# A change to a kernel

A Trainium2 kernel in Tile for eight cores. Each change is traced through the code before it is run; then its result is given, and at the end why.

## The inputs

From the reference program:

~~~python
D_MODEL = 2048
BATCH = 1
SEQ = 512
DEPTH = 1
CHUNK = 128
GM_WIDTH = D_MODEL // 4
GM_HEAD_DIM = 128
GM_HEADS = GM_WIDTH // GM_HEAD_DIM
ATT_WIDTH = D_MODEL // 4
ATT_HEAD_DIM = 64
ATT_HEADS = ATT_WIDTH // ATT_HEAD_DIM
ATT_KV_HEADS = ATT_HEADS // 4
KV_WIDTH = ATT_KV_HEADS * ATT_HEAD_DIM
WINDOW = 128
SSM_WIDTH = D_MODEL // 2
SSM_HEAD_DIM = 64
SSM_HEADS = SSM_WIDTH // SSM_HEAD_DIM
SSM_GROUPS = 2
SSM_STATE = 128
CONV_WIDTH = 4
BC_WIDTH = SSM_GROUPS * SSM_STATE
CONV_CH = SSM_WIDTH + 2 * BC_WIDTH
MIX_WIDTH = GM_WIDTH + ATT_WIDTH + SSM_WIDTH
IN_SIZES = (GM_WIDTH, GM_WIDTH, ATT_WIDTH, KV_WIDTH, KV_WIDTH, SSM_WIDTH, CONV_CH, SSM_HEADS)
IN_WIDTH = 2 * GM_WIDTH + ATT_WIDTH + 2 * KV_WIDTH + SSM_WIDTH + CONV_CH + SSM_HEADS
D_FF = 4 * D_MODEL
NEG_INF = -1e30
EPS = 1e-6
kernel_name = 'hybrid_gmlp_swa_ssd_parallel_heads'
_drawn_inputs = setup_float32
def setup_float32(seed: int = 0) -> dict:
    key = jax.random.key(0)
    ks = jax.random.split(key, 26)
    L, D = DEPTH, D_MODEL
    def nrm(k, shape, scale):
        return jax.random.normal(k, shape, jnp.float32) * scale
    dt0 = jnp.exp(jax.random.uniform(ks[15], (L, SSM_HEADS), jnp.float32, np.log(1e-3), np.log(1e-1)))
    return {
        'x': nrm(ks[0], (BATCH, SEQ, D), 1.0),
        'c': nrm(ks[1], (BATCH, D), 1.0),
        'ada_w': nrm(ks[2], (L, D, 6 * D), 0.5 * D ** -0.5),
        'ada_b': nrm(ks[3], (L, 6 * D), 0.02),
        'norm1_g': 1.0 + nrm(ks[4], (L, D), 0.05),
        'w_in': nrm(ks[5], (L, D, IN_WIDTH), D ** -0.5),
        'gm_ln_g': 1.0 + nrm(ks[6], (L, GM_HEADS, GM_HEAD_DIM), 0.05),
        'gm_ln_b': nrm(ks[7], (L, GM_HEADS, GM_HEAD_DIM), 0.02),
        'gm_ws': nrm(ks[8], (L, GM_HEADS, CHUNK, CHUNK), CHUNK ** -0.5),
        'gm_bs': 1.0 + nrm(ks[9], (L, GM_HEADS, CHUNK), 0.05),
        'gm_norm_g': 1.0 + nrm(ks[10], (L, GM_WIDTH), 0.05),
        'attn_sinks': nrm(ks[11], (L, ATT_HEADS), 0.5),
        'attn_norm_g': 1.0 + nrm(ks[12], (L, ATT_WIDTH), 0.05),
        'conv_w': nrm(ks[13], (L, CONV_WIDTH, CONV_CH), CONV_WIDTH ** -0.5),
        'conv_b': nrm(ks[14], (L, CONV_CH), 0.02),
        'dt_bias': dt0 + jnp.log(-jnp.expm1(-dt0)),
        'a_log': jnp.log(jax.random.uniform(ks[16], (L, SSM_HEADS), jnp.float32, 1.0, 16.0)),
        'd_skip': 1.0 + nrm(ks[17], (L, SSM_HEADS), 0.1),
        'ssm_norm_g': 1.0 + nrm(ks[18], (L, SSM_WIDTH), 0.05),
        'w_out': nrm(ks[19], (L, MIX_WIDTH, D), MIX_WIDTH ** -0.5),
        'norm2_g': 1.0 + nrm(ks[20], (L, D), 0.05),
        'w_mlp1': nrm(ks[21], (L, D, D_FF), D ** -0.5),
        'w_mlp2': nrm(ks[22], (L, D_FF, D), D_FF ** -0.5),
        'final_norm_g': 1.0 + nrm(ks[23], (D,), 0.05),
    }
def setup_float32(seed=0):
    import zlib
    import numpy as np
    out = dict(_drawn_inputs(seed))
    spreads = {}
    factors = {'norm1_g': 3.137,
     'gm_ln_g': 104.527,
     'gm_ln_b': 200.0,
     'gm_bs': 74.667,
     'gm_norm_g': 7.046,
     'attn_sinks': 31.707,
     'attn_norm_g': 8.0,
     'conv_b': 8.0,
     'd_skip': 116.938,
     'ssm_norm_g': 5.164,
     'norm2_g': 5.097}
    for name, (base, spread) in spreads.items():
        noise = np.random.default_rng([zlib.crc32(name.encode()), seed]).standard_normal(out[name].shape)
        drawn = base * np.exp(spread * noise) if base else spread * noise
        out[name] = __import__('jax').numpy.asarray(drawn.astype(out[name].dtype))
    for name, factor in factors.items():
        out[name] = (out[name] * factor).astype(out[name].dtype)
    return out
def setup_inputs():
    return {k: jnp.asarray(v).astype(jnp.bfloat16) for k, v in setup_float32(0).items()}
~~~

## The kernel

This version passes the check below. Parts that the changes do not touch are left out, as marked.

~~~python
from concourse import mybir
import concourse.bass as bass
from concourse.masks import make_identity
BF = mybir.dt.bfloat16
F32 = mybir.dt.float32
ALU = mybir.AluOpType
ACTF = mybir.ActivationFunctionType
AX = mybir.AxisListType
CORES8 = ("core_a", "core_b", "hbm")
D = 2048
T = 512
NCH = 4
PAY2 = 128 + 4
PAY3 = 256 + 2
PAY5 = 128 + 1
OFF_U, OFF_V, OFF_Q, OFF_K, OFF_VA, OFF_Z, OFF_X = 0, 512, 1024, 1536, 1664, 1792, 2816
OFF_B = OFF_X + 1024
OFF_C = OFF_B + 256
OFF_DT = OFF_X + 1536
def input_shard_spec():
    return {
        "c": (None, CORES8),
        "ada_w": (None, CORES8, None),
        "gm_ln_g": (None, ("core_a", "core_b"), "hbm"),
        "gm_ln_b": (None, ("core_a", "core_b"), "hbm"),
        "gm_ws": (None, ("core_a", "core_b"), None, None),
        "gm_bs": (None, ("core_a", "core_b"), None),
        "gm_norm_g": (None, CORES8),
        "attn_norm_g": (None, CORES8),
        "attn_sinks": (None, CORES8),
        "dt_bias": (None, CORES8),
        "a_log": (None, CORES8),
# ... lines 33 to 40 left out
def kernel(tc, ins, outs):
    nc = tc.nc
    V, S, P, PE = nc.vector, nc.scalar, nc.gpsimd, nc.tensor
    G8 = [list(range(8))]
    out_ap = outs[0]
    ins = {k: v[tuple(slice(None) for _ in v.shape)] for k, v in ins.items()}
    spid = nc.sync.partition_id()
    gpid = nc.gpsimd.partition_id()
    vpid = nc.vector.partition_id()
# ... lines 50 to 55 left out
    ):
        _n = [0]
        def pt(shape, dt, name):
            return perm.tile(shape, dt, name=name)
        def acc(dt=F32):
            return psa.tile([128, 512] if dt == F32 else [128, 1024], dt, name="acc", tag="acc")
        def mps(dt=F32):
            return psm.tile([128, 512] if dt == F32 else [128, 1024], dt, name="mps", tag="mps")
        pools = {"cur": tmp, "tmp": tmp}
        WO_TAGS = {"rsm", "xssq", "xrs", "s4", "r4", "rb"}
        SYNC = mybir.DependencyInfo(mybir.DependencyClass.Sync, mybir.DependencyReason.DATA)
        def tt(shape, dt, name, bufs=2):
            pool = tmp if name in WO_TAGS else pools["cur"]
            return pool.tile(shape, dt, name=name, tag=name, bufs=bufs)
        chain = []
        def load(out, in_, after=None):
            d = nc.sync.dma_start(out=out, in_=in_)
            if after is not None:
                tc.add_manual_dep(d.ins, after.ins.name, SYNC, reason="exchange first")
            if len(chain) >= 2:
                tc.add_manual_dep(d.ins, chain[-2].ins.name, SYNC, reason="bounded loads")
            chain.append(d)
            return d
        crow = pt([2, 128], BF, "crow")
        nc.sync.dma_start(out=crow[:], in_=ins["c"][0].rearrange("(r p) -> r p", p=128))
        xr = r0.tile([128, 4, D], BF, name="xr", offset=16384)
        for t in range(4):
            nc.sync.dma_start(out=xr[:, t], in_=ins["x"][0, t * 128:(t + 1) * 128, :])
        adaw = ins["ada_w"][0].rearrange("(k p) n -> p k n", p=128)
        ada1 = r0.tile([128, 2, 4096], BF, name="ada1", offset=0)
        for k in range(2):
            nc.sync.dma_start(out=ada1[:, k], in_=adaw[:, k, 0:4096])
        modr = pt([128, 8, 32], F32, "modr")
        modr2 = pt([128, 8, 64], F32, "modr2")
        e1r = pt([128, 8, T], BF, "e1r")
        e2r = [pt([128, 8, 2 * PAY2], F32, f"e2r{c}") for c in range(2)]
        e3r = [pt([128, 8, PAY3], F32, f"e3r{c}") for c in range(2)]
        w2a = pt([128, 8, 1024], BF, "w2a")
        wo = pt([128, 16, 256], BF, "wo")
        ph1_cm = tc.sbuf_pool(name="ph1", bufs=1)
        ph1 = ph1_cm.__enter__()
        tmp1_cm = tc.sbuf_pool(name="tmp1", bufs=2)
        pools["cur"] = tmp1_cm.__enter__()
        ident = pt([128, 128], BF, "ident")
        make_identity(nc, ident[:])
        RT = ph1.tile([128, 128], BF, name="RT")
        V.memset(RT[:], 0.0)
        P.dma_start(out=RT[0:16], in_=ins["norm1_g"][0].rearrange("(r p) -> r p", p=128))
        P.dma_start(out=RT[16:112], in_=ins["ada_b"][0].rearrange("(r p) -> r p", p=128))
        RT2 = ph1.tile([16, 128], BF, name="RT2")
# ... lines 106 to 111 left out
        def wtile(name):
            return ph1.tile([128, 16, 128], BF, name=name)
        wUQ, wV, wX, wZ, wX1 = [wtile(n) for n in ("wUQ", "wV", "wX", "wZ", "wX1")]
        wdt = ph1.tile([128, 16, 2], BF, name="wdt")
        P.memset(wX1[:, :, 64:128], 0.0)
        vx = (spid // 2) * 128 + (1 - spid % 2) * 64
        half = (spid // 2) % 2
        nc.sync.dma_start(out=wX1[:, :, 0:64], in_=win[:, :, bass.ds(half * 256 + (spid // 4) * 128 + (spid % 2) * 64 + OFF_B, 64)])
        nc.sync.dma_start(out=wX1[:, :, bass.ds((spid % 2) * 32 + 64, 32)], in_=win[:, :, bass.ds(half * 128 + (spid // 4) * 64 + (spid % 2) * 32 + OFF_K, 32)])
        hv = ph1.tile([128, 3, 2], BF, name="hv")
        sinkb = ph1.tile([128, 1], BF, name="sinkb")
        RT3 = ph1.tile([8, 128], BF, name="RT3")
        V.memset(RT3[:], 0.0)
        wsr = ph1.tile([128, 128], BF, name="wsr")
        lbr = ph1.tile([1, 128], BF, name="lbr")
        V.memset(lbr[:], 0.0)
        bsr = ph1.tile([1, 128], BF, name="bsr")
        fgr = pt([128, 256], BF, "fgr")
        nc.sync.dma_start(out=hv[:, 0], in_=ins["dt_bias"].to_broadcast([128, 2]))
        nc.sync.dma_start(out=hv[:, 1], in_=ins["a_log"].to_broadcast([128, 2]))
        cneg = pt([128, 8], F32, "cneg")
        V.memset(cneg[:], -0.5)
# ... lines 134 to 138 left out
        V.memset(onec[:], 1.0)
        onesb = pt([128, 128], BF, "onesb")
        V.memset(onesb[:], 1.0)
        selg = pt([128, 2], BF, "selg")
        V.memset(selg[:], 0.0)
        V.memset(selg[0:64, 0:1], 1.0)
        V.memset(selg[64:128, 1:2], 1.0)
        amask = ph1.tile([128, 260], BF, name="amask")
        V.memset(amask[:], 0.0)
        dmask = ph1.tile([128, 4, 128], BF, name="dmask")
# ... lines 149 to 153 left out
        def rsqrt(out, ssq, n, eps, w):
            m = tt([128, 8], F32, "rsm")
            V.tensor_scalar(out=m[:, 0:w], in0=ssq, scalar1=1.0 / n, scalar2=eps, op0=ALU.mult, op1=ALU.add)
            P.tensor_tensor(out=out, in0=m[:, 0:w], in1=cneg[:, 0:w], op=ALU.pow)
        EN = mybir.EngineType
        man = tc.manual_schedule(engines={EN.PE, EN.DVE, EN.Activation, EN.Pool})
        man.__enter__()
        pc = mps(BF)
        PE.transpose(pc[:, 0:2], crow[:], ident[0:2, 0:2])
        cact = pt([128, 2], BF, "cact")
        cth = pt([128, 2], F32, "cth")
        S.activation(cth[:], pc[:, 0:2], ACTF.Tanh, scale=0.5)
        cT = pt([128, 2], F32, "cT")
        S.activation(cT[:], pc[:, 0:2], ACTF.Copy, scale=0.5)
        V.scalar_tensor_tensor(out=cact[:], in0=cth[:], scalar=1.0, in1=cT[:], op0=ALU.add, op1=ALU.mult)
        hT = ph1.tile([128, 16, T], BF, name="hT")
        modp1 = pt([128, 32], F32, "modp1")
        mk0 = pt([128, 32], F32, "mk0")
        pm1 = [None]
        def x_stats(t):
            ssq = tt([128, 1], F32, "xssq", 4)
            jv = tt([128, 16, 128], BF, "mx")[:].rearrange("p a b -> p (a b)")
            if t == 1:
                V.scalar_tensor_tensor(out=jv, in0=xr[:, t], scalar=1.0, in1=xr[:, t], op0=ALU.mult, op1=ALU.mult, accum_out=ssq[:])
            else:
                S.activation(jv, xr[:, t], ACTF.Square, accum_out=ssq[:])
            return ssq
        def x_rstd(ssq):
            rs = tt([128, 1], F32, "xrs", 4)
            rsqrt(rs[:], ssq[:], D, 1e-6, 1)
            return rs
        def x_scale(t, rs):
            V.tensor_scalar(out=xr[:, t], in0=xr[:, t], scalar1=rs[:], scalar2=None, op0=ALU.mult)
        def x_transpose(t):
            for half in range(2):
                px = mps(BF)
                for i in range(8):
                    k = half * 8 + i
                    PE.transpose(px[:, i * 128:(i + 1) * 128], xr[:, t, k * 128:(k + 1) * 128], ident[:])
                dst = hT[:, half * 8:half * 8 + 8, t * 128:(t + 1) * 128]
                srcv = px[:].rearrange("p (k q) -> p k q", q=128)
                if half == 0:
                    V.tensor_copy(dst, srcv)
                else:
                    S.copy(dst, srcv)
        def ada_first(k):
            if k == 0:
                pm1[0] = acc()
            pm = pm1[0]
            for j in range(32):
                PE.matmul(pm[:, k * 32 + j:k * 32 + j + 1], lhsT=ada1[:, k, j * 128:(j + 1) * 128], rhs=cact[:, k:k + 1], start=True, stop=True)
            if k == 0:
                V.tensor_copy(mk0[:], pm[:, 0:32])
                return None
            return V.tensor_add(modp1[:], mk0[:], pm[:, 32:64])
# ... lines 209 to 226 left out
        RTT = pt([128, 128], F32, "RTT")
# ... lines 228 to 234 left out
        RTH = pt([128, 16], F32, "RTH")
        V.tensor_copy(RTH[:, 4:8], RTT2[:, 4:8])
        V.tensor_scalar(out=RTH[:, 0:4], in0=RTT2[:, 0:4], scalar1=0.5, scalar2=None, op0=ALU.mult)
        V.tensor_scalar(out=RTH[:, 8:9], in0=RTT2[:, 8:9], scalar1=0.5, scalar2=None, op0=ALU.mult)
        pwm = acc()
# ... lines 240 to 243 left out
        def gather(dst, src, sem):
            inc = cc.remote_dma_broadcast_einops(dst[:], src[:], remote_sem=cc.sems[sem], repeat="R p f -> S p R f")
            cc.wait_inc(cc.sems[sem], inc, acquire=[dst[:]])
        gather(modr, modp1, 0)
        dgw = ph1.tile([128, 9, 128], BF, name="dgw")
# ... lines 249 to 268 left out
        for q in range(2):
            ad = r0.tile([128, 2, 4096], BF, name=f"adq{q}", offset=16384 * q)
# ... lines 271 to 274 left out
        xo = ph1.tile([128, 4, 256], BF, name="xo")
# ... lines 276 to 279 left out
        def single(shape, dt, name):
            return ph1.tile(shape, dt, name=name)
        def silu(dst, src, **kw):
            S.activation(dst, src, ACTF.Silu, **kw)
        def ck(c):
            return slice(c * 128, (c + 1) * 128)
# ... lines 286 to 295 left out
        V.tensor_reduce(out=mod1[:], in_=modr[:].rearrange("p r f -> p f r"), axis=AX.X, op=ALU.add)
        V.tensor_add(mod1[:], mod1[:], RTT[:, 16:48])
        G1 = pt([128, 16], F32, "G1")
        V.scalar_tensor_tensor(out=G1[:], in0=mod1[:, 16:32], scalar=1.0, in1=RTT[:, 0:16], op0=ALU.add, op1=ALU.mult)
# ... lines 300 to 305 left out
        def proj_T(w, p=None, ks=range(16)):
            if p is None:
                p = acc()
            for k in ks:
                PE.matmul(p[:], lhsT=w[:, k], rhs=hT[:, k], start=(k == 0), stop=(k == 15))
            return p
        def proj_tok(w, p, cs):
            for c in cs:
                for k in range(16):
                    PE.matmul(p[:, ck(c)], lhsT=hT[:, k, ck(c)], rhs=w[:, k], start=(k == 0), stop=(k == 15))
# ... lines 316 to 323 left out
        def dt_part(cs):
            for c in cs:
                for k in range(16):
                    PE.matmul(pdt[:, 2 * c:2 * c + 2], lhsT=hT[:, k, ck(c)], rhs=wdt[:, k], start=(k == 0), stop=(k == 15))
# ... lines 328 to 337 left out
        V.tensor_tensor(out=dtp[:], in0=pdt[:, 0:8].rearrange("p (c h) -> p c h", h=2), in1=hv[:, 0].unsqueeze(1).to_broadcast([128, 4, 2]), op=ALU.add)
        ax = single([128, 4, 2], F32, "ax")
        V.tensor_scalar(out=ax[:], in0=dtp[:], scalar1=-1.0, scalar2=None, op0=ALU.mult)
        V.tensor_tensor(out=ax[:], in0=ax[:], in1=dtp[:], op=ALU.min)
# ... lines 342 to 348 left out
        V.scalar_tensor_tensor(out=dt[:], in0=dtp[:], scalar=0.0, in1=ax[:], op0=ALU.max, op1=ALU.add)
        da = single([128, 4, 2], F32, "da")
        V.scalar_tensor_tensor(out=da[:], in0=dt[:], scalar=-1.0, in1=arep[:].unsqueeze(1).to_broadcast([128, 4, 2]), op0=ALU.mult, op1=ALU.mult)
# ... lines 352 to 362 left out
        V.tensor_scalar(out=nacs[:], in0=pcs[:, 0:8], scalar1=-1.0, scalar2=None, op0=ALU.mult)
# ... lines 364 to 378 left out
        def decays(b):
            par = pars[b]
            S.activation(cdec[:, 4 * b:4 * b + 4], par[:].rearrange("p (a b) -> p a b", a=4)[:, :, 127], ACTF.Exp)
            for i in range(4):
                g = 4 * b + i
                S.activation(Db[:, g], par[:, i * 128:(i + 1) * 128], ACTF.Exp, bias=nacs[:, g:g + 1])
# ... lines 385 to 390 left out
        V.scalar_tensor_tensor(out=xs[:].rearrange("p c h q -> p (c h q)"), in0=xth[:], scalar=1.0, in1=pxs[:], op0=ALU.add, op1=ALU.mult)
# ... lines 392 to 395 left out
        V.tensor_tensor(out=xdt[:], in0=xsv, in1=dt[:].rearrange("p a b -> p (a b)").unsqueeze(2).to_broadcast([128, 8, 64]), op=ALU.mult)
# ... lines 397 to 415 left out
        L = single([128, 8, 128], BF, "L")
        def make_L(b):
            V.tensor_tensor(out=L[:, 4 * b:4 * b + 4].rearrange("p (c h) l -> p c h l", h=2), in0=pcb[:, b * 256:(b + 1) * 256].rearrange("p (c l) -> p c l", c=2).unsqueeze(2).to_broadcast([128, 2, 2, 128]), in1=Db[:, 4 * b:4 * b + 4].rearrange("p (c h) l -> p c h l", h=2), op=ALU.mult)
        xd2 = single([128, 6, 64], BF, "xd2")
        V.tensor_tensor(out=xd2[:], in0=xdt[:, 0:6], in1=Db[:, 0:6, 127:128].to_broadcast([128, 6, 64]), op=ALU.mult)
# ... lines 421 to 424 left out
        V.tensor_tensor(out=wsT[:], in0=pr[:, 128:256], in1=trif[:], op=ALU.mult)
# ... lines 426 to 452 left out
        py = mps()
# ... lines 454 to 465 left out
        V.tensor_tensor(out=y[:].rearrange("p (c h) q -> p c h q", h=2), in0=xs[:], in1=hv[:, 2].unsqueeze(1).unsqueeze(3).to_broadcast([128, 4, 2, 64]), op=ALU.mult)
        V.tensor_tensor(out=y[:], in0=y[:], in1=py[:].rearrange("p (g q) -> p g q", g=8), op=ALU.add)
        modp2 = pt([128, 64], F32, "modp2")
        def ada_rest(q):
            ad = ads[q]
            pm = mps()
            for j in range(32):
                for k in range(2):
                    PE.matmul(pm[:, j:j + 1], lhsT=ad[:, k, j * 128:(j + 1) * 128], rhs=cact[:, k:k + 1], start=(k == 0), stop=(k == 1))
            S.copy(modp2[:, q * 32:(q + 1) * 32], pm[:, 0:32])
# ... lines 476 to 487 left out
        def gate_stats(h):
            for c in (2 * h, 2 * h + 1):
                st6 = tt([128, 6], F32, "st6")
                V.bn_stats(out=st6[:], in_=v2[:, c])
                V.bn_aggr(out=mv[:, c], in_=st6[:])
            rsqrt(rv4[:, 2 * h:2 * h + 2], mv[:, 2 * h:2 * h + 2, 1], 1.0, 1e-5, 2)
        def attn_out(h):
            po = mps()
            for c in (2 * h, 2 * h + 1):
                for b in range(J0[c] // 128, 2):
                    PE.matmul(po[:, (c % 2) * 128:(c % 2 + 1) * 128], lhsT=bv[:, c - 1 + b, 64:192], rhs=pTs[h][:, (c % 2) * 256 + b * 128:(c % 2) * 256 + (b + 1) * 128], start=(b == J0[c] // 128), stop=(b == 1))
            S.copy(ga[64:128, 2 * h:2 * h + 2], po[64:128, 0:256].rearrange("p (c t) -> p c t", c=2))
        vns = single([128, NCH, 128], BF, "vns")
        def gate_norm(h):
            for c in (2 * h, 2 * h + 1):
                V.tensor_scalar(out=vns[:, c], in0=v2[:, c], scalar1=mv[:, c, 0:1], scalar2=rv4[:, c:c + 1], op0=ALU.subtract, op1=ALU.mult)
        def gate(h):
            cs = slice(2 * h, 2 * h + 2)
            pg = mps()
            for c in (2 * h, 2 * h + 1):
                PE.matmul(pg[:, (c % 2) * 128:(c % 2 + 1) * 128], lhsT=vns[:, c], rhs=wsT[:], start=True, stop=True)
            V.scalar_tensor_tensor(out=gt[0:64, cs], in0=pg[0:64, 0:256].rearrange("p (c t) -> p c t", c=2), scalar=RTT3[0:64, 4:5], in1=gconst[0:64].unsqueeze(1).to_broadcast([64, 2, 128]), op0=ALU.mult, op1=ALU.add)
            V.tensor_tensor(out=ga[0:64, cs], in0=gt[0:64, cs], in1=u2[0:64, h * 256:(h + 1) * 256].rearrange("p (c t) -> p c t", c=2), op=ALU.mult)
        sqs = {}
        def ga_sq(h):
            sq = sqs[h] = tt([128, 2, 128], BF, "sq")
            V.tensor_tensor(out=sq[:], in0=ga[:, 2 * h:2 * h + 2], in1=ga[:, 2 * h:2 * h + 2], op=ALU.mult)
            pv = payp[h][:].rearrange("p (c w) -> p c w", c=2)
            V.tensor_scalar(out=pv[:, :, 64:128].bitcast(BF), in0=ga[:, 2 * h:2 * h + 2], scalar1=RTT3[:, 2:3], scalar2=None, op0=ALU.mult)
        def ga_pay(h):
            pv = payp[h][:].rearrange("p (c w) -> p c w", c=2)
            pst = mps()
            for c in range(2):
                PE.matmul(pst[:, 2 * c:2 * c + 2], lhsT=sqs[h][:, c], rhs=selg[:], start=True, stop=True)
            V.tensor_copy(pv[:, :, 128:130], pst[:, 0:4].rearrange("p (c s) -> p c s", c=2))
        def z_silu(h):
            cs = slice(2 * h, 2 * h + 2)
            silu(zs[:, cs], pZs[h][:, 0:256].rearrange("p (c f) -> p c f", c=2))
        def z_mul(h):
            cs = slice(2 * h, 2 * h + 2)
            V.tensor_tensor(out=yb[:, cs], in0=yv[:, cs], in1=zs[:, cs], op=ALU.mult)
        def z_pay(h):
            pyt = mps(BF)
            for c in range(2):
                PE.transpose(pyt[:, c * 128:(c + 1) * 128], yb[:, 2 * h + c], ident[:])
            pv = payp[h][:].rearrange("p (c w) -> p c w", c=2)
            for c in (2 * h, 2 * h + 1):
                yj = tt([128, 128], BF, "yj")
                S.activation(yj[:], yb[:, c], ACTF.Square, accum_out=yss[:, c:c + 1])
            V.tensor_scalar(out=pv[:, :, 0:64].bitcast(BF), in0=pyt[:, 0:256].rearrange("p (c f) -> p c f", c=2), scalar1=RTT3[:, 3:4], scalar2=None, op0=ALU.mult)
            return V.tensor_tensor(out=pv[:, :, 130:132], in0=gsel[:].unsqueeze(1).to_broadcast([128, 2, 2]), in1=yss[:, 2 * h:2 * h + 2].unsqueeze(2).to_broadcast([128, 2, 2]), op=ALU.mult)
        v2 = single([128, NCH, 128], F32, "v2")
        pZs = [None, None]
        def proj_pair(w, p, c):
            for k in range(16):
                PE.matmul(p[:, (c % 2) * 128:(c % 2 + 1) * 128], lhsT=hT[:, k, ck(c)], rhs=w[:, k], start=(k == 0), stop=(k == 15))
        def v_pair(h):
            pV = acc()
            proj_pair(wV, pV, 2 * h)
            proj_pair(wV, pV, 2 * h + 1)
            S.activation(v2[:, 2 * h:2 * h + 2].rearrange("p a b -> p (a b)"), pV[:, 0:256], ACTF.Gelu_apprx_tanh)
        v_pair(0)
        prw = mps()
        PE.matmul(prw[0:1, 0:128], lhsT=onec[:], rhs=wsT[:], start=True, stop=True)
        rw = single([1, 128], BF, "rw")
        V.tensor_copy(rw[:], prw[0:1, 0:128])
        S.activation(u2[:], uq[0:64], ACTF.Gelu_apprx_tanh)
        v_pair(1)
        warm2 = single([128, 1], F32, "warm2")
# ... lines 557 to 559 left out
        for h in range(2):
            ppt = mps(BF)
            lo = J0[2 * h]
            for c in (2 * h, 2 * h + 1):
                for b in range(J0[c] // 128, 2):
                    PE.transpose(ppt[:, (c % 2) * 256 + b * 128:(c % 2) * 256 + (b + 1) * 128], prob[:, c, b * 128:(b + 1) * 128], ident[:])
            pT = single([128, 512], BF, f"pT{h}")
            V.tensor_copy(pT[:, lo:512], ppt[:, lo:512])
            pTs.append(pT)
        gate_norm(0)
        pyo = mps()
        for c in range(1, NCH):
            for h in range(2):
                PE.matmul(pyo[:, (c - 1) * 128:c * 128], lhsT=sel[0:64, 2 + h, ck(c)], rhs=Sb[:, c - 1, h], start=(h == 0), stop=(h == 1))
        pgc = mps()
        PE.matmul(pgc[:, 0:128], lhsT=lbr[:], rhs=rw[:], start=True, stop=False)
        PE.matmul(pgc[:, 0:128], lhsT=onesb[0:1, :], rhs=bsr[:], start=False, stop=True)
        gconst = single([128, 128], F32, "gconst")
        V.tensor_copy(gconst[:], pgc[:, 0:128])
        yo = single([128, 6, 64], F32, "yo")
        V.tensor_tensor(out=yo[:], in0=pyo[:, 0:384].rearrange("p (g q) -> p g q", g=6), in1=eacs[:].rearrange("p a b -> p (a b)")[:, 2:8].unsqueeze(2).to_broadcast([128, 6, 64]), op=ALU.mult)
        V.tensor_tensor(out=y[:, 2:8], in0=y[:, 2:8], in1=yo[:], op=ALU.add)
        pZs[0] = acc()
        proj_pair(wZ, pZs[0], 0)
        proj_pair(wZ, pZs[0], 1)
# ... lines 585 to 594 left out
        gate_norm(1)
        pZs[1] = acc()
        proj_pair(wZ, pZs[1], 2)
        attn_out(1)
# ... lines 599 to 602 left out
        warm3 = pt([128, 1], F32, "warm3")
        S.activation(warm3[:], epst[:], ACTF.Sqrt)
        z_mul(1)
        ada_rest(1)
# ... lines 607 to 610 left out
        w1h = [r0.tile([128, 8, 1024], BF, name=f"w1{kh}", offset=16384 * kh) for kh in range(2)]
        w1v = ins["w_mlp1"][0].rearrange("(k p) n -> p k n", p=128)
        for n, (kh, q) in enumerate(((0, 0), (0, 1), (1, 0), (1, 1), (0, 2), (1, 2), (0, 3), (1, 3))):
            load(w1h[kh][:, :, 256 * q:256 * (q + 1)], w1v[:, 8 * kh:8 * kh + 8, 256 * q:256 * (q + 1)], after=e2i if n == 2 else None)
        w2v = ins["w_mlp2"][0].rearrange("(k p) n -> p k n", p=128)
        for q in range(2):
            for kh in range(2):
                load(w2a[:, 4 * kh:4 * kh + 4, 512 * q:512 * (q + 1)], w2v[:, 4 * kh:4 * kh + 4, 512 * q:512 * (q + 1)])
        xT = pt([128, 2, T], BF, "xT")
        pxo = mps(BF)
        for i in range(2):
            for t in range(4):
                PE.transpose(pxo[:, i * 512 + t * 128:i * 512 + (t + 1) * 128], xo[:, t, i * 128:(i + 1) * 128], ident[:])
        S.copy(xT[:], pxo[:].rearrange("p (a t) -> p a t", a=2))
        tmp1_cm.__exit__(None, None, None)
        ph1_cm.__exit__(None, None, None)
        ph2_cm = tc.sbuf_pool(name="ph2", bufs=1)
        ph2 = ph2_cm.__enter__()
        tmp2_cm = tc.sbuf_pool(name="tmp2", bufs=2)
        pools["cur"] = tmp2_cm.__enter__()
        w2b = ph2.tile([128, 8, 1024], BF, name="w2b")
# ... lines 632 to 634 left out
        x1 = ph2.tile([128, 2, 2, 256], F32, name="x1")
        x1tok = ph2.tile([128, NCH, 256], BF, name="x1tok")
        def wprep(p):
            ev = e2r[p][:].rearrange("p r (c w) -> p r c w", c=2)
            s8 = tt([128, 2, 4], F32, "s4")
            V.tensor_reduce(out=s8[:], in_=ev[:, :, :, 128:132].rearrange("p r c s -> p c s r"), axis=AX.X, op=ALU.add)
            r8 = tt([128, 2, 4], F32, "r4")
            S.activation(r8[:], s8[:], ACTF.Sqrt, scale=1.0 / 512, bias=epst[:])
            rb = tt([128, 2, 4], BF, "rb")
            with nc.allow_low_precision("bf16 rstd, as the bf16 activations it scales"):
                V.reciprocal(rb[:], r8[:])
            return rb
        def wrows(rb):
            prs = mps()
            for i in range(2):
                for c in range(2):
                    PE.matmul(prs[:, i * 256 + c * 128:i * 256 + (c + 1) * 128], lhsT=rb[:, c, 2 + i:3 + i].to_broadcast([128, 128]), rhs=ident[:], start=True, stop=True)
            rag = tt([128, 2, 2, 64], BF, "rag")
            V.tensor_copy(rag[:], rb[:, :, 0:2].unsqueeze(3).to_broadcast([128, 2, 2, 64]))
            pra = mps()
            for c in range(2):
                PE.matmul(pra[:, c * 128:(c + 1) * 128], lhsT=rag[:, c].rearrange("p a b -> p (a b)"), rhs=ident[:], start=True, stop=True)
            rs = tt([128, 2, 2, 128], BF, "rrs")
            S.copy(rs[:].rearrange("p a b c -> p (a b c)"), prs[:])
            ra = tt([128, 2, 128], BF, "rra")
            S.copy(ra[:].rearrange("p a b -> p (a b)"), pra[:, 0:256])
            return rs, ra
        def wscale(p, rs, ra):
            ev = e2r[p][:].rearrange("p r (c w) -> p r c w", c=2)
            mx = tt([128, 16, 2, 128], BF, "mx", 2)
            bvw = ev[:, :, :, 0:128].bitcast(BF)
            for g in range(2):
                V.tensor_tensor(out=mx[:, 4 * g:4 * g + 4], in0=bvw[:, 4 * g:4 * g + 4, :, 0:128], in1=rs[:, g].unsqueeze(1).to_broadcast([128, 4, 2, 128]), op=ALU.mult)
            for g in range(2):
                V.tensor_tensor(out=mx[:, 8 + 4 * g:12 + 4 * g], in0=bvw[:, 4 * g:4 * g + 4, :, 128:256], in1=ra[:].unsqueeze(1).to_broadcast([128, 4, 2, 128]), op=ALU.mult)
            return mx
        def wmm(p, mx, po, ks):
            for k in ks:
                for i in range(2):
                    PE.matmul(po[i][:, 0:256], lhsT=wo[:, k, i * 128:(i + 1) * 128], rhs=mx[:, k].rearrange("p c t -> p (c t)"), start=(k == 0), stop=(k == 15))
        def wfin_a(p, po):
            pay = ph2.tile([128, PAY3], F32, name=f"pay3{p}")
            payb = pay[:, 0:256].bitcast(BF)
            sq = ph2.tile([128, 2, 256], BF, name=f"sq3{p}")
            for i in range(2):
                V.scalar_tensor_tensor(out=x1[:, p, i], in0=po[i][:, 0:256], scalar=g1o[:, i:i + 1], in1=xT[:, i, p * 256:(p + 1) * 256], op0=ALU.mult, op1=ALU.add)
                S.activation(sq[:, i], x1[:, p, i], ACTF.Square)
                V.tensor_scalar(out=payb[:, i * 256:(i + 1) * 256], in0=x1[:, p, i], scalar1=G2[:, i:i + 1], scalar2=None, op0=ALU.mult)
            return pay, sq
        def wfin_b(p, pay, sq):
            pst = mps()
            for c in range(2):
                for i in range(2):
                    PE.matmul(pst[:, c:c + 1], lhsT=sq[:, i, c * 128:(c + 1) * 128], rhs=onec[:], start=(i == 0), stop=(i == 1))
            V.tensor_copy(pay[:, 256:258], pst[:, 0:2])
            gather(e3r[p], pay, 6 + p)
        def x1_tokens(p):
            x1b = ph2.tile([128, 2, 256], BF, name=f"x1b{p}")
            S.copy(x1b[:], x1[:, p])
            pxt = mps(BF)
            for c in range(2):
                for i in range(2):
                    PE.transpose(pxt[:, c * 256 + i * 128:c * 256 + (i + 1) * 128], x1b[:, i, c * 128:(c + 1) * 128], ident[:])
            V.tensor_copy(x1tok[:, 2 * p:2 * p + 2], pxt[:, 0:512].rearrange("p (c f) -> p c f", c=2))
        pb1 = mps()
        b1h = pt([128, 8], F32, "b1h")
        def b1_part(kh, fs):
            for f in fs:
                for k in range(8):
                    PE.matmul(pb1[:, f:f + 1], lhsT=w1h[kh][:, k, f * 128:(f + 1) * 128], rhs=sh2[:, kh * 8 + k:kh * 8 + k + 1], start=(k == 0), stop=(k == 7))
        po0 = [acc() for _ in range(2)]
        rb0 = wprep(0)
        pwm = acc()
        for i in range(4):
            PE.matmul(pwm[:], lhsT=ident[:], rhs=wo[:, 0:2], start=True, stop=True)
        mx0 = wscale(0, *wrows(rb0))
        wmm(0, mx0, po0, range(16))
        rb1 = wprep(1)
        mod2 = pt([128, 4, 16], F32, "mod2")
        V.tensor_reduce(out=mod2[:].rearrange("p a b -> p (a b)"), in_=modr2[:].rearrange("p r f -> p f r"), axis=AX.X, op=ALU.add)
        V.tensor_add(mod2[:].rearrange("p a b -> p (a b)"), mod2[:].rearrange("p a b -> p (a b)"), RTT[:, 48:112])
        modo = pt([128, 4, 2], F32, "modo")
        V.tensor_copy(modo[:], mod2[:, :, bass.ds(vpid * 2, 2)])
        g1o = modo[:, 0]
        G2 = pt([128, 2], F32, "G2")
        V.scalar_tensor_tensor(out=G2[:], in0=modo[:, 2], scalar=1.0, in1=RTT3[:, 0:2], op0=ALU.add, op1=ALU.mult)
        sh2 = pt([128, 16], BF, "sh2")
        V.tensor_copy(sh2[:], mod2[:, 1])
        row1 = wrows(rb1)
        f0 = wfin_a(0, po0)
        wfin_b(0, *f0)
        mx1 = wscale(1, *row1)
        po1 = [acc() for _ in range(2)]
        wmm(1, mx1, po1, range(16))
        f1 = wfin_a(1, po1)
        b1c = pt([128, 8], F32, "b1c")
        tmp2_cm.__exit__(None, None, None)
        ph3_cm = tc.sbuf_pool(name="ph3", bufs=1)
        ph3 = ph3_cm.__enter__()
        tmp3_cm = tc.sbuf_pool(name="tmp3", bufs=2)
        pools["cur"] = tmp3_cm.__enter__()
        e4r = [ph3.tile([128, 8, 256], BF, name=f"e4r{c}") for c in range(NCH)]
        e5r = [ph3.tile([128, 8, PAY5], F32, name=f"e5r{c}") for c in range(NCH)]
        rsq2 = ph2.tile([128, NCH], F32, name="rsq2")
        def mlp1(p):
            rv = e3r[p][:, :, 0:256].bitcast(BF)
            ss = tt([128, 2], F32, "ss3")
            V.tensor_reduce(out=ss[:], in_=e3r[p][:, :, 256:258].rearrange("p r s -> p s r"), axis=AX.X, op=ALU.add)
            ms = tt([128, 2], F32, "ms3")
            V.tensor_scalar(out=ms[:], in0=ss[:], scalar1=1.0 / D, scalar2=1e-6, op0=ALU.mult, op1=ALU.add)
            V.reciprocal(rsq2[:, 2 * p:2 * p + 2], ms[:])
            sr = tt([128, 2], BF, "sr3")
            S.activation(sr[:], ms[:], ACTF.Sqrt)
            hid = hids[p] = tt([128, 8, 256], BF, "hid")
            rr = tt([128, 256], F32, "rr1")
            for f in range(8):
                ph = acc()
                for k in range(16):
                    PE.matmul(ph[:, 0:256], lhsT=w1h[k // 8][:, k % 8, f * 128:(f + 1) * 128], rhs=rv[:, k // 2, (k % 2) * 256:(k % 2 + 1) * 256], start=(k == 0), stop=(k == 15))
                if f == 0:
                    prr = mps()
                    for c in range(2):
                        PE.matmul(prr[:, c * 128:(c + 1) * 128], lhsT=sr[:, c:c + 1].to_broadcast([128, 128]), rhs=ident[:], start=True, stop=True)
                    S.copy(rr[:], prr[:, 0:256])
                if p == 0:
                    pb1 = mps()
                    for k in range(16):
                        PE.matmul(pb1[:, 0:1], lhsT=w1h[k // 8][:, k % 8, f * 128:(f + 1) * 128], rhs=sh2[:, k:k + 1], start=(k == 0), stop=(k == 15))
                    S.copy(b1c[:, f:f + 1], pb1[:, 0:1])
                rl = tt([128, 256], F32, "rl")
                V.scalar_tensor_tensor(out=rl[:], in0=rr[:], scalar=b1c[:, f:f + 1], in1=ph[:, 0:256], op0=ALU.mult, op1=ALU.add)
                V.scalar_tensor_tensor(out=hid[:, f], in0=rl[:], scalar=0.0, in1=rl[:], op0=ALU.max, op1=ALU.mult)
                yield
        def mlp2(c, hid, between):
            mo = tt([128, 2048], BF, "mo")
            for n in range(4):
                pq = acc()
                w2 = w2a if n < 2 else w2b
                for k in range(8):
                    PE.matmul(pq[:], lhsT=hid[:, k, (c % 2) * 128:(c % 2 + 1) * 128], rhs=w2[:, k, (n % 2) * 512:(n % 2 + 1) * 512], start=(k == 0), stop=(k == 7))
                if c == NCH - 1 and n == 3:
                    V.tensor_copy(mo[:, 1536:1792], pq[:, 0:256])
                    S.copy(mo[:, 1792:2048], pq[:, 256:512])
                elif n % 2 == 0:
                    V.tensor_copy(mo[:, n * 512:(n + 1) * 512], pq[:])
                else:
                    S.copy(mo[:, n * 512:(n + 1) * 512], pq[:])
                for f in between.get(n, ()):
                    f()
            inc = cc2.remote_dma_broadcast_einops(e4r[c][:], mo[:].rearrange("p (s f) -> p s f", s=8), remote_sem=cc2.sems[c], rearrange="R p S f -> S p R f")
            cc2.wait_inc(cc2.sems[c], inc, acquire=[e4r[c][:]])
        def finish(c):
            if c == NCH - 1:
                ps = mps()
                for r in range(8):
                    PE.matmul(ps[:, 0:256], lhsT=ident[:], rhs=e4r[c][:, r], start=(r == 0), stop=(r == 7))
            else:
                ps = tt([128, 4, 256], F32, "psum4", 1)
                V.tensor_tensor(out=ps[:], in0=e4r[c][:, 0:4], in1=e4r[c][:, 4:8], op=ALU.add)
                V.tensor_tensor(out=ps[:, 0:2], in0=ps[:, 0:2], in1=ps[:, 2:4], op=ALU.add)
                V.tensor_tensor(out=ps[:, 0], in0=ps[:, 0], in1=ps[:, 1], op=ALU.add)
                ps = ps[:, 0]
            t1 = tt([128, 256], F32, "f1")
            V.scalar_tensor_tensor(out=t1[:], in0=ps[:, 0:256], scalar=rsq2[:, c:c + 1], in1=g2rep[:], op0=ALU.mult, op1=ALU.mult)
            V.tensor_tensor(out=t1[:], in0=t1[:], in1=x1tok[:, c], op=ALU.add)
            pay = tt([128, PAY5], F32, "pay5")
            jk = tt([128, 256], BF, "jk5")
            S.activation(jk[:], t1[:], ACTF.Square, accum_out=pay[:, 128:129])
            V.tensor_tensor(out=pay[:, 0:128].bitcast(BF), in0=t1[:], in1=fgr[:], op=ALU.mult)
            inc = cc2.remote_dma_broadcast_einops(e5r[c][:], pay[:], remote_sem=cc2.sems[4 + c], repeat="R p f -> S p R f")
            cc2.wait_inc(cc2.sems[4 + c], inc, acquire=[e5r[c][:]])
        def store(c):
            ss = tt([128, 1], F32, "ss5")
            V.tensor_reduce(out=ss[:], in_=e5r[c][:, :, 128:129].rearrange("p r s -> p s r"), axis=AX.X, op=ALU.add)
            r1 = tt([128, 1], F32, "r5")
            S.activation(r1[:], ss[:], ACTF.Sqrt, scale=1.0 / D, bias=epst[:])
            V.reciprocal(r1[:], r1[:])
            ot = tt([128, 8, 256], BF, "ot", 2)
            if c < NCH - 1:
                V.tensor_scalar(out=ot[:], in0=e5r[c][:, :, 0:128].bitcast(BF), scalar1=r1[:], scalar2=None, op0=ALU.mult)
                nc.sync.dma_start(out=out_ap[0, c * 128:(c + 1) * 128, :], in_=ot[:].rearrange("p r f -> p (r f)"))
            else:
                V.tensor_scalar(out=ot[:, 0:5], in0=e5r[c][:, 0:5, 0:128].bitcast(BF), scalar1=r1[:], scalar2=None, op0=ALU.mult)
                S.activation(ot[:, 5:8], e5r[c][:, 5:8, 0:128].bitcast(BF), ACTF.Copy, scale=r1[:])
                nc.sync.dma_start(out=out_ap[0, c * 128:(c + 1) * 128, 0:1280], in_=ot[:, 0:5].rearrange("p r f -> p (r f)"))
                nc.scalar.dma_start(out=out_ap[0, c * 128:(c + 1) * 128, 1280:2048], in_=ot[:, 5:8].rearrange("p r f -> p (r f)"))
        hids = {}
        first = mlp1(0)
        next(first)
        wfin_b(1, *f1)
        x1_tokens(0)
        g2rep = pt([128, 256], F32, "g2rep")
        pgr = mps()
        for i in range(2):
            dg = ph2.tile([128, 128], BF, name=f"dg{i}")
            V.tensor_scalar(out=dg[:], in0=ident[:], scalar1=modo[:, 3, i:i + 1], scalar2=None, op0=ALU.mult)
            PE.matmul(pgr[:, i * 128:(i + 1) * 128], lhsT=onesb[:], rhs=dg[:], start=True, stop=True)
        V.tensor_copy(g2rep[:], pgr[:, 0:256])
        next(first)
        x1_tokens(1)
        for _ in first:
            pass
        cc_cm.__exit__(None, None, None)
        cc2_cm = tc.collective(replica_groups=G8, shared_outs=[e[:] for e in e4r] + [e[:] for e in e5r], sems=8)
        cc2 = cc2_cm.__enter__()
        for _ in mlp1(1):
            pass
        mlp2(0, hids[0], {})
        mlp2(1, hids[0], {1: [lambda: finish(0)]})
        mlp2(2, hids[1], {0: [lambda: store(0)], 1: [lambda: finish(1)]})
        mlp2(3, hids[1], {0: [lambda: store(1)], 1: [lambda: finish(2)]})
        store(2)
        finish(NCH - 1)
        store(NCH - 1)
        man.__exit__(None, None, None)
        cc2_cm.__exit__(None, None, None)
        tmp3_cm.__exit__(None, None, None)
# ... lines 852 to 854 left out
~~~

## The check

Each version is built for the chip and then run in the instruction-level simulator with its race detector on. The run must end, and the outputs must be finite and agree with the reference within bounds. A version can fail by a data race, a semaphore race, a deadlock, NaN or inf, wrong values, a read of memory that it has not written, or a refusal by the build. The simulator fills memory that was never written with NaN and refuses most reads of bytes that still belong to an earlier tile. Tile gives a tile its slot at its first write; tiles of one tag take their slots in the order in which the code first writes them, while other ready work may be reordered; a deadlock over slots is found when the kernel is built.

## Change 1, to the kernel above

~~~diff
--- before.py
+++ after.py
@@ -11,7 +11,7 @@
 T = 512
 NCH = 4
 PAY2 = 128 + 4
-PAY3 = 256 + 2
+PAY3 = 2 * 129 + 2
 PAY5 = 128 + 1
 OFF_U, OFF_V, OFF_Q, OFF_K, OFF_VA, OFF_Z, OFF_X = 0, 512, 1024, 1536, 1664, 1792, 2816
 OFF_B = OFF_X + 1024
@@ -674,19 +674,20 @@
                     PE.matmul(po[i][:, 0:256], lhsT=wo[:, k, i * 128:(i + 1) * 128], rhs=mx[:, k].rearrange("p c t -> p (c t)"), start=(k == 0), stop=(k == 15))
         def wfin_a(p, po):
             pay = ph2.tile([128, PAY3], F32, name=f"pay3{p}")
-            payb = pay[:, 0:256].bitcast(BF)
+            payb = pay[:, 0:258].bitcast(BF)
+            V.tensor_copy(payb.rearrange("p (i t) -> p i t", i=2)[:, :, 256:258], modo[:, 1].unsqueeze(2).to_broadcast([128, 2, 2]))
             sq = ph2.tile([128, 2, 256], BF, name=f"sq3{p}")
             for i in range(2):
                 V.scalar_tensor_tensor(out=x1[:, p, i], in0=po[i][:, 0:256], scalar=g1o[:, i:i + 1], in1=xT[:, i, p * 256:(p + 1) * 256], op0=ALU.mult, op1=ALU.add)
                 S.activation(sq[:, i], x1[:, p, i], ACTF.Square)
-                V.tensor_scalar(out=payb[:, i * 256:(i + 1) * 256], in0=x1[:, p, i], scalar1=G2[:, i:i + 1], scalar2=None, op0=ALU.mult)
+                V.tensor_scalar(out=payb[:, i * 258:i * 258 + 256], in0=x1[:, p, i], scalar1=G2[:, i:i + 1], scalar2=None, op0=ALU.mult)
             return pay, sq
         def wfin_b(p, pay, sq):
             pst = mps()
             for c in range(2):
                 for i in range(2):
                     PE.matmul(pst[:, c:c + 1], lhsT=sq[:, i, c * 128:(c + 1) * 128], rhs=onec[:], start=(i == 0), stop=(i == 1))
-            V.tensor_copy(pay[:, 256:258], pst[:, 0:2])
+            V.tensor_copy(pay[:, 258:260], pst[:, 0:2])
             gather(e3r[p], pay, 6 + p)
         def x1_tokens(p):
             x1b = ph2.tile([128, 2, 256], BF, name=f"x1b{p}")
@@ -718,8 +719,8 @@
         g1o = modo[:, 0]
         G2 = pt([128, 2], F32, "G2")
         V.scalar_tensor_tensor(out=G2[:], in0=modo[:, 2], scalar=1.0, in1=RTT3[:, 0:2], op0=ALU.add, op1=ALU.mult)
-        sh2 = pt([128, 16], BF, "sh2")
-        V.tensor_copy(sh2[:], mod2[:, 1])
+        g2b = pt([128, 16], BF, "g2b")
+        V.tensor_copy(g2b[:], mod2[:, 3])
         row1 = wrows(rb1)
         f0 = wfin_a(0, po0)
         wfin_b(0, *f0)
@@ -727,7 +728,6 @@
         po1 = [acc() for _ in range(2)]
         wmm(1, mx1, po1, range(16))
         f1 = wfin_a(1, po1)
-        b1c = pt([128, 8], F32, "b1c")
         tmp2_cm.__exit__(None, None, None)
         ph3_cm = tc.sbuf_pool(name="ph3", bufs=1)
         ph3 = ph3_cm.__enter__()
@@ -737,9 +737,9 @@
         e5r = [ph3.tile([128, 8, PAY5], F32, name=f"e5r{c}") for c in range(NCH)]
         rsq2 = ph2.tile([128, NCH], F32, name="rsq2")
         def mlp1(p):
-            rv = e3r[p][:, :, 0:256].bitcast(BF)
+            rv = e3r[p][:, :, 0:258].bitcast(BF)
             ss = tt([128, 2], F32, "ss3")
-            V.tensor_reduce(out=ss[:], in_=e3r[p][:, :, 256:258].rearrange("p r s -> p s r"), axis=AX.X, op=ALU.add)
+            V.tensor_reduce(out=ss[:], in_=e3r[p][:, :, 258:260].rearrange("p r s -> p s r"), axis=AX.X, op=ALU.add)
             ms = tt([128, 2], F32, "ms3")
             V.tensor_scalar(out=ms[:], in0=ss[:], scalar1=1.0 / D, scalar2=1e-6, op0=ALU.mult, op1=ALU.add)
             V.reciprocal(rsq2[:, 2 * p:2 * p + 2], ms[:])
@@ -747,60 +747,66 @@
             S.activation(sr[:], ms[:], ACTF.Sqrt)
             hid = hids[p] = tt([128, 8, 256], BF, "hid")
             rr = tt([128, 256], F32, "rr1")
-            for f in range(8):
-                ph = acc()
+            phs = [None] * 8
+            def up(f):
+                phs[f] = acc()
                 for k in range(16):
-                    PE.matmul(ph[:, 0:256], lhsT=w1h[k // 8][:, k % 8, f * 128:(f + 1) * 128], rhs=rv[:, k // 2, (k % 2) * 256:(k % 2 + 1) * 256], start=(k == 0), stop=(k == 15))
-                if f == 0:
-                    prr = mps()
-                    for c in range(2):
-                        PE.matmul(prr[:, c * 128:(c + 1) * 128], lhsT=sr[:, c:c + 1].to_broadcast([128, 128]), rhs=ident[:], start=True, stop=True)
-                    S.copy(rr[:], prr[:, 0:256])
-                if p == 0:
-                    pb1 = mps()
-                    for k in range(16):
-                        PE.matmul(pb1[:, 0:1], lhsT=w1h[k // 8][:, k % 8, f * 128:(f + 1) * 128], rhs=sh2[:, k:k + 1], start=(k == 0), stop=(k == 15))
-                    S.copy(b1c[:, f:f + 1], pb1[:, 0:1])
+                    o = (k % 2) * 258
+                    PE.matmul(phs[f][:, 0:257], lhsT=w1h[k // 8][:, k % 8, f * 128:(f + 1) * 128], rhs=rv[:, k // 2, o:o + 257], start=(k == 0), stop=(k == 15))
+            def act(f):
+                b1 = tt([128, 1], F32, "b1")
+                V.tensor_copy(b1[:], phs[f][:, 256:257])
                 rl = tt([128, 256], F32, "rl")
-                V.scalar_tensor_tensor(out=rl[:], in0=rr[:], scalar=b1c[:, f:f + 1], in1=ph[:, 0:256], op0=ALU.mult, op1=ALU.add)
+                V.scalar_tensor_tensor(out=rl[:], in0=rr[:], scalar=b1[:], in1=phs[f][:, 0:256], op0=ALU.mult, op1=ALU.add)
                 V.scalar_tensor_tensor(out=hid[:, f], in0=rl[:], scalar=0.0, in1=rl[:], op0=ALU.max, op1=ALU.mult)
+            up(0)
+            up(1)
+            prr = mps()
+            for c in range(2):
+                PE.matmul(prr[:, c * 128:(c + 1) * 128], lhsT=sr[:, c:c + 1].to_broadcast([128, 128]), rhs=ident[:], start=True, stop=True)
+            S.copy(rr[:], prr[:, 0:256])
+            act(0)
+            act(1)
+            yield
+            for f in range(2, 8):
+                up(f)
+                act(f)
                 yield
         def mlp2(c, hid, between):
             mo = tt([128, 2048], BF, "mo")
             for n in range(4):
-                pq = acc()
                 w2 = w2a if n < 2 else w2b
-                for k in range(8):
-                    PE.matmul(pq[:], lhsT=hid[:, k, (c % 2) * 128:(c % 2 + 1) * 128], rhs=w2[:, k, (n % 2) * 512:(n % 2 + 1) * 512], start=(k == 0), stop=(k == 7))
-                if c == NCH - 1 and n == 3:
-                    V.tensor_copy(mo[:, 1536:1792], pq[:, 0:256])
-                    S.copy(mo[:, 1792:2048], pq[:, 256:512])
-                elif n % 2 == 0:
-                    V.tensor_copy(mo[:, n * 512:(n + 1) * 512], pq[:])
-                else:
-                    S.copy(mo[:, n * 512:(n + 1) * 512], pq[:])
+                parts = ((0, 256), (256, 512)) if c == NCH - 1 and n == 3 else ((0, 512),)
+                for a, b in parts:
+                    pq = acc()
+                    for k in range(8):
+                        PE.matmul(pq[:, a:b], lhsT=hid[:, k, (c % 2) * 128:(c % 2 + 1) * 128], rhs=w2[:, k, (n % 2) * 512 + a:(n % 2) * 512 + b], start=(k == 0), stop=(k == 7))
+                    o = slice(n * 512 + a, n * 512 + b)
+                    V.scalar_tensor_tensor(out=mo[:, o], in0=pq[:, a:b], scalar=rsq2[:, c:c + 1], in1=g2f[:, o], op0=ALU.mult, op1=ALU.mult)
                 for f in between.get(n, ()):
                     f()
             inc = cc2.remote_dma_broadcast_einops(e4r[c][:], mo[:].rearrange("p (s f) -> p s f", s=8), remote_sem=cc2.sems[c], rearrange="R p S f -> S p R f")
             cc2.wait_inc(cc2.sems[c], inc, acquire=[e4r[c][:]])
         def finish(c):
             if c == NCH - 1:
-                ps = mps()
+                pwm = acc()
+                for i in range(12):
+                    PE.matmul(pwm[:], lhsT=ident[:], rhs=w2a[:, 0, 0:512], start=True, stop=True)
+                t1 = mps()
+                PE.matmul(t1[:, 0:256], lhsT=ident[:], rhs=x1tok[:, c], start=True, stop=False)
                 for r in range(8):
-                    PE.matmul(ps[:, 0:256], lhsT=ident[:], rhs=e4r[c][:, r], start=(r == 0), stop=(r == 7))
+                    PE.matmul(t1[:, 0:256], lhsT=ident[:], rhs=e4r[c][:, r], start=False, stop=(r == 7))
             else:
                 ps = tt([128, 4, 256], F32, "psum4", 1)
                 V.tensor_tensor(out=ps[:], in0=e4r[c][:, 0:4], in1=e4r[c][:, 4:8], op=ALU.add)
                 V.tensor_tensor(out=ps[:, 0:2], in0=ps[:, 0:2], in1=ps[:, 2:4], op=ALU.add)
-                V.tensor_tensor(out=ps[:, 0], in0=ps[:, 0], in1=ps[:, 1], op=ALU.add)
-                ps = ps[:, 0]
-            t1 = tt([128, 256], F32, "f1")
-            V.scalar_tensor_tensor(out=t1[:], in0=ps[:, 0:256], scalar=rsq2[:, c:c + 1], in1=g2rep[:], op0=ALU.mult, op1=ALU.mult)
-            V.tensor_tensor(out=t1[:], in0=t1[:], in1=x1tok[:, c], op=ALU.add)
+                V.tensor_tensor(out=ps[:, 0], in0=ps[:, 0], in1=x1tok[:, c], op=ALU.add)
+                t1 = tt([128, 256], F32, "f1")
+                V.tensor_tensor(out=t1[:], in0=ps[:, 0], in1=ps[:, 1], op=ALU.add)
             pay = tt([128, PAY5], F32, "pay5")
             jk = tt([128, 256], BF, "jk5")
-            S.activation(jk[:], t1[:], ACTF.Square, accum_out=pay[:, 128:129])
-            V.tensor_tensor(out=pay[:, 0:128].bitcast(BF), in0=t1[:], in1=fgr[:], op=ALU.mult)
+            S.activation(jk[:], t1[:, 0:256], ACTF.Square, accum_out=pay[:, 128:129])
+            V.tensor_tensor(out=pay[:, 0:128].bitcast(BF), in0=t1[:, 0:256], in1=fgr[:], op=ALU.mult)
             inc = cc2.remote_dma_broadcast_einops(e5r[c][:], pay[:], remote_sem=cc2.sems[4 + c], repeat="R p f -> S p R f")
             cc2.wait_inc(cc2.sems[4 + c], inc, acquire=[e5r[c][:]])
         def store(c):
@@ -810,27 +816,22 @@
             S.activation(r1[:], ss[:], ACTF.Sqrt, scale=1.0 / D, bias=epst[:])
             V.reciprocal(r1[:], r1[:])
             ot = tt([128, 8, 256], BF, "ot", 2)
-            if c < NCH - 1:
-                V.tensor_scalar(out=ot[:], in0=e5r[c][:, :, 0:128].bitcast(BF), scalar1=r1[:], scalar2=None, op0=ALU.mult)
-                nc.sync.dma_start(out=out_ap[0, c * 128:(c + 1) * 128, :], in_=ot[:].rearrange("p r f -> p (r f)"))
-            else:
-                V.tensor_scalar(out=ot[:, 0:5], in0=e5r[c][:, 0:5, 0:128].bitcast(BF), scalar1=r1[:], scalar2=None, op0=ALU.mult)
-                S.activation(ot[:, 5:8], e5r[c][:, 5:8, 0:128].bitcast(BF), ACTF.Copy, scale=r1[:])
-                nc.sync.dma_start(out=out_ap[0, c * 128:(c + 1) * 128, 0:1280], in_=ot[:, 0:5].rearrange("p r f -> p (r f)"))
-                nc.scalar.dma_start(out=out_ap[0, c * 128:(c + 1) * 128, 1280:2048], in_=ot[:, 5:8].rearrange("p r f -> p (r f)"))
+            for h, q in ((0, nc.sync), (1, nc.scalar if c == NCH - 1 else nc.sync)):
+                V.tensor_scalar(out=ot[:, 4 * h:4 * h + 4], in0=e5r[c][:, 4 * h:4 * h + 4, 0:128].bitcast(BF), scalar1=r1[:], scalar2=None, op0=ALU.mult)
+                q.dma_start(out=out_ap[0, c * 128:(c + 1) * 128, 1024 * h:1024 * (h + 1)], in_=ot[:, 4 * h:4 * h + 4].rearrange("p r f -> p (r f)"))
         hids = {}
+        g2f = ph2.tile([128, 2048], BF, name="g2f")
         first = mlp1(0)
         next(first)
         wfin_b(1, *f1)
         x1_tokens(0)
-        g2rep = pt([128, 256], F32, "g2rep")
-        pgr = mps()
-        for i in range(2):
-            dg = ph2.tile([128, 128], BF, name=f"dg{i}")
-            V.tensor_scalar(out=dg[:], in0=ident[:], scalar1=modo[:, 3, i:i + 1], scalar2=None, op0=ALU.mult)
-            PE.matmul(pgr[:, i * 128:(i + 1) * 128], lhsT=onesb[:], rhs=dg[:], start=True, stop=True)
-        V.tensor_copy(g2rep[:], pgr[:, 0:256])
-        next(first)
+        for q in range(4):
+            pgr = mps()
+            for j in range(4):
+                PE.matmul(pgr[:, j * 128:(j + 1) * 128], lhsT=g2b[:, 4 * q + j:4 * q + j + 1].to_broadcast([128, 128]), rhs=ident[:], start=True, stop=True)
+            S.copy(g2f[:, q * 512:(q + 1) * 512], pgr[:])
+            if q == 1:
+                next(first)
         x1_tokens(1)
         for _ in first:
             pass
~~~

### Trace

1. The hunks in order.
   - `PAY3` goes from 258 to 260, resizing `pay3{p}` and `e3r`.
   - `wfin_a` packs two bf16 blocks of 258, with the shift `modo[:, 1]` in columns 256 and 257. `wfin_b` puts the statistics at 258:260.
   - `sh2` gives way to `g2b`, and `b1c` goes.
   - `mlp1` is regrouped: `up` computes 257 columns, and `act` takes the bias from column 256.
   - `mlp2` scales by `rsq2` and `g2f` at evacuation.
   - `finish` drops that scaling. Its last chunk sums in PSUM, after warming matmuls into an `acc` bank.
   - `store` uses equal halves.
   - `g2f` (ph2, 4096 bytes) replaces `g2rep` and `dg`.

2. Payload coverage. `payb = pay[:, 0:258].bitcast(BF)` has 516 elements.
   - Block i=0 writes 0:256 and i=1 writes 258:514, through `i * 258:i * 258 + 256`.
   - The copy writes 256, 257, 514 and 515. Its source `modo[:, 1]` is [128, 2], broadcast to [128, 2, 2], which matches the view.
   - Floats 258 and 259 come from `pst[:, 0:2]`.
   - All 260 floats exist before `gather(e3r[p], pay, 6 + p)`, and `repeat="R p f -> S p R f"` takes its width from the tile. No unwritten byte is sent.

3. Is `modo` written before the new read? `V.tensor_copy(modo[:], mod2[:, :, bass.ds(vpid * 2, 2)])` precedes `f0 = wfin_a(0, po0)`, and Tile carries the dependency. This closes.

4. Reading the payload. `rv` is [128, 8, 516], and `o = (k % 2) * 258`.
   - k=0 reads rank 0, 0:257; k=1 reads rank 0, 258:515; k=7 reads rank 3, 258:515; k=15 reads rank 7, 258:515.
   - The starts lie 516 bytes apart, which is element aligned.
   - The output is 257 fp32, or 1028 bytes, inside one 2 KiB bank. The Trainium skill's page on PSUM limits one matmul output to one bank of 512 fp32.
   - Column 256 sums W1ᵀ times the shift over all 16 k, with feature block k = 2·rank + i, the order in which `modo` slices `mod2`. It equals the old `b1c`, and the shift was bf16 before too.

5. Is `sh2` still reached? Only `b1_part` names it, and no printed line calls that function. Since the name is looked up only at a call, removing it does no harm on the printed lines.

6. `mlp1` slots: could `up(0)` and `up(1)` exhaust `acc`? The pool's depth is left out. `wmm(0, mx0, po0, range(16))` alternates i=0 and i=1 into two open `acc` tiles, so two slots exist. `po1` is read in `wfin_a(1, po1)` before `first` starts. `act(0)` and `act(1)` then free both banks, and `up(2)` needs only one. PE does not wait on a later instruction of its own: `prr` sits in `mps`, and `act` waits only for `rr` and the two sums. No cycle.

7. Operands of `act`. `b1` is a fp32 [128, 1] SBUF scalar copied from PSUM. The following `scalar_tensor_tensor` has `rr` in SBUF and one PSUM tensor. The PSUM page's rule of at most one PSUM tensor input for VectorE is kept. The copy and its reader share an engine; a tile dependency runs through `b1`, so Tile orders them.

8. Exchange order. The first `next(first)` now runs two f trips before `wfin_b(1, *f1)`. Its wait is for `e3r[0]`, and every core sends that in `wfin_b(0, *f0)` earlier. No core needs payload 1 in order to send payload 0, so this does not hang.

9. `g2f`. Output[m, n] = Σk g2b[k, 4q+j]·ident[k, n] = g2b[n, 4q+j], at column (4q+j)·128+n.
   - q=0 fills 0:512, q=1 fills 512:1024, and q=3 fills 1536:2048, all before `mlp2(0, ...)`.
   - This is `mod2[:, 3]`, k-major as `modo` slices it. `mo` is split as "p (s f)" with 256 columns per destination, which is the same order.
   - Both operands are bf16.

10. The algebra of `mlp2`. Partition t of `pq` is token t of chunk c, and `rsq2[:, 2 * p:2 * p + 2]` is written per token in `mlp1(p)`, p=1 before `mlp2(2)`.
    - Scaling each core's partial before the sum is the same linear map; rounding to bf16 moves relative to the scale only.
    - For c=3, n=3 the parts are 0:256 and 256:512, each in its own `acc`. Weight columns are 512+a:512+b of `w2b`, and output columns 1536+a:1536+b. All 2048 columns of `mo` are written.

11. VectorE now evacuates every bank: can it jam? In `mlp2(3)` the order is n=0, `store(1)`, n=1, `finish(2)`, n=2, n=3. `store(1)` waits for payloads sent in `finish(1)`, inside `mlp2(2)`. `finish(2)` waits for `e4r[2]`, sent at the end of `mlp2(2)`. Both sends come earlier on every core. PE may stall but resumes.

12. `finish`. For c<3, `ps[:, 0]` gains `x1tok`, then `t1` adds `ps[:, 1]`, so all eight shares and the residual enter once. For c=3 the `x1tok` matmul has `start=True`, and the eight that follow have `start=False`, in one bank with one group. `x1tok[:, 3]` comes from `x1_tokens(1)`. The group cannot inherit old bits, since `start=True` clears them.

13. Do ScalarE and VectorE collide reading PSUM `t1`? `S.activation(jk[:], t1[:, 0:256], ...)` and the `fgr` product both read that bank. The PSUM page says even two reads on different engines collide. Tile serialises same-bank pairs of two engines within a tensor, so they are ordered. The warming bank `pwm` is a separate `acc` tile with initialised operands `ident` and `w2a`, and nobody reads it.

14. `store`. h=0 covers ranks 0 to 3 and columns 0:1024; h=1 covers ranks 4 to 7 and 1024:2048. Both halves are written before their DMA.

15. Space while `tmp3` is open, padded to 32 bytes: printed perm tiles 74432, r0 32768 by its offsets, ph2 32864, ph3 32896, `tmp3` 37312, `tmp` about 512. The sum is about 210784 against about 208 KiB. Growth is near 2.7 KiB: +4096 for `g2f`, +128 for `e3r`, +64 for `b1`, less 1024, 512 and 32. Tiles on left-out lines are not counted, so the total is not complete; the printed part fits.

16. Weighing. No fault followed from the printed code. The riskiest new access is the 257-column read of `e3r`, and the line `payb.rearrange("p (i t)", i=2)[:, :, 256:258]` supplies its last column before the send. The remaining doubt is SBUF space. The forecast is that the version passes.

Verdict before the run: it passes the check (chance of passing: 83 in 100).

### Result

The version passed the check.

## Why change 1 passed

A near version read memory that it had not written, or went out of bounds:

~~~text
concourse.bass_interp.WorkerFailure: Worker process crashed during simulation: 2 (exit code 1), 3 (exit code 1), 4 (exit code 1), 5 (exit code 1), 6 (exit code 1), 7 (exit code 1), 8 (exit code 1)
Worker 2 raised RuntimeError: Attempt to read data for sbuf tensor pay30_1332 (id: 159) accessed memory that's potentially conflicting with
- dmask_191 (line 148, id: 41)
(The other workers' errors are in this exception's `raised`, and on stderr.)
~~~

From that version to this one:

~~~diff
--- before.py
+++ after.py
@@ -676,5 +676,5 @@
             pay = ph2.tile([128, PAY3], F32, name=f"pay3{p}")
             payb = pay[:, 0:258].bitcast(BF)
-            V.tensor_copy(payb.rearrange("p (i t) -> p i t", i=2)[:, :, 256], modo[:, 1])
+            V.tensor_copy(payb.rearrange("p (i t) -> p i t", i=2)[:, :, 256:258], modo[:, 1].unsqueeze(2).to_broadcast([128, 2, 2]))
             sq = ph2.tile([128, 2, 256], BF, name=f"sq3{p}")
             for i in range(2):
~~~

The payload was the place most likely to break. The change widens `pay3{p}` to 260 floats and places two bf16 blocks of 258 in its first 258 floats, but each `V.tensor_scalar` fills only 256 of each block. Elements 256, 257, 514 and 515 depend on one line:

`V.tensor_copy(payb.rearrange("p (i t) -> p i t", i=2)[:, :, 256:258], modo[:, 1].unsqueeze(2).to_broadcast([128, 2, 2]))`

It writes all four. `wfin_b` fills floats 258 and 259 before `gather(e3r[p], pay, 6 + p)` sends the whole tile.

The near version wrote only `[:, :, 256]`, leaving elements 257 and 515 unwritten. No matmul needs them: `o:o + 257` ends at 256 and at 514. The gather, however, reads the entire `src[:]`. In the near version's run the simulator refused a read of `pay30_1332` because it touched bytes still belonging to `dmask_191`, a ph1 tile whose space ph2 reuses. The message does not name the reading instruction; on the printed lines only `gather(e3r[p], pay, 6 + p)` reads that tile. The rule comes from the check and the message: for most reads, this one included, every byte read must have been written under the present tile, used or not.

On a chip the stale padding would be copied and never multiplied; not run.

The trace in hindsight. Step 2 decided it: it counts 256, 257, 514 and 515 as written and floats 258 and 259 before the gather; of these the near version lacked elements 257 and 515. Step 16 names the 257-column read of `e3r` as the riskiest access; the near version's refusal was on the source tile `pay30_1332`, yet the line step 16 cites is the one that prevents it. Step 6 infers two `acc` slots while the pool's depth is left out, and step 15's space total omits tiles on left-out lines. The pass settles both, for the build and the simulator.

To carry over. When a payload tile sent whole gains padding or alignment elements, check that every element is written under that tile before the send, including those that no later computation uses.
